# A change to a kernel

A Trainium2 kernel in raw Bass. Each change is traced through the code before it is run; then its result is given, and at the end why.

## The inputs

From the reference program:

~~~python
D_MODEL = 1024
BATCH = 1
SEQ = 256
DEPTH = 2
N_MIXERS = 2
RET_QK_DIM = 256
RET_HEADS = D_MODEL // RET_QK_DIM
RET_V_DIM = 2 * RET_QK_DIM
RET_QK = RET_HEADS * RET_QK_DIM
RET_V = RET_HEADS * RET_V_DIM
RET_CHUNK = 128
ROPE_BASE = 10000.0
DILATED_PAIRS = ((128, 1), (512, 4), (2048, 16))
ATT_GROUPS = 3
ATT_HEAD_DIM = 64
ATT_HEADS = D_MODEL // ATT_HEAD_DIM
ATT_GROUP_W = ATT_HEADS * ATT_HEAD_DIM
BAND_BLOCK = 128
NUM_BUCKETS = 32
MAX_DISTANCE = 2048
D_FF = ((8 * D_MODEL + 3 * 256 - 1) // (3 * 256)) * 256
DEEPNORM_ALPHA = (2 * DEPTH) ** 0.25
DEEPNORM_BETA = (8 * DEPTH) ** -0.25
LN_EPS = 1e-5
GN_EPS = 1e-5
D_MIX = D_MODEL
ATT_HEADS_2 = 8
ATT_HD = 64
D_ATT = ATT_HEADS_2 * ATT_HD
D_CONV = 256
CONV_GROUPS = 4
CONV_K = 31
D_RNN = 256
RNN_BLOCKS = 4
RNN_BD = D_RNN // RNN_BLOCKS
RNN_CONV_K = 4
RG_C = 8.0
Q_BLOCK = 128
EPS = 1e-6
Q0, Q1 = 0, D_ATT
K0, K1 = Q1, Q1 + D_ATT
V0, V1 = K1, K1 + D_ATT
F0, F1 = V1, V1 + ATT_HEADS_2
R0, R1 = C1, C1 + D_RNN
def setup_inputs(seed=0):
    out = dict(first_inputs(seed))
    for name, value in second_inputs(seed + 1).items():
        if name != "x":
            out[name + "_2"] = value
    return out
def setup_inputs(seed=0):
    import zlib
    import numpy as np
    out = dict(_drawn_inputs(seed))
    spreads = {}
    factors = {'rel_bias': 2.99,
     'norm1_g_2': 4.299,
     'conv_dw_b_2': 11.632,
     'conv_ln_g_2': 42.876,
     'conv_ln_b_2': 44.051,
     'rg_conv_b_2': 2.8,
     'rg_b_r_2': 24.07,
     'rg_b_i_2': 8.0,
     'norm2_g_2': 29.693,
     'final_g_2': 35.296}
    for name, (base, spread) in spreads.items():
        noise = np.random.default_rng([zlib.crc32(name.encode()), seed]).standard_normal(out[name].shape)
        drawn = base * np.exp(spread * noise) if base else spread * noise
        out[name] = __import__('jax').numpy.asarray(drawn.astype(out[name].dtype))
    for name, factor in factors.items():
        out[name] = (out[name] * factor).astype(out[name].dtype)
    return out
~~~

## The kernel

This version passes the check below. Parts that the changes do not touch are left out, as marked.

~~~python
from contextlib import ExitStack
import numpy as np
import concourse.bass as bass
from concourse import mybir
F32 = mybir.dt.float32
F32R = mybir.dt.float32r
U32 = mybir.dt.uint32
ACT = mybir.ActivationFunctionType
ALU = mybir.AluOpType
AX = mybir.AxisListType.X
P = 128
T = 256
D = 1024
DB = D // P
TILE = 1024
# ... lines 16 to 22 left out
BUCKETS, MAXD = 32, 2048
# ... lines 24 to 27 left out
NK, TOPK = 128, 16
# ... lines 29 to 35 left out
FFN_TILES = 6 * FU
ATT_TILES = 80
B2_TILES = 21 + 8 + 16 + 128 + 128
U_PICK, U_FREE = 56, 64
U_STEPS = 64
START = {"ret": 0, "ffn0": 64, "att": 64 + FFN_TILES, "ffn1": 64 + FFN_TILES + ATT_TILES}
# ... lines 42 to 47 stand in the diff
B_ORDER = [0, 5, 6, 1, 3, 2, 4] + [9 + j + 4 * m for j in range(4) for m in range(3)] + [7, 8]
PAIR = {"ret": 0, "ffn0": 8, "ffn1": 8 + FU, "b0": 8 + 2 * FU, "b1": 8 + 2 * FU + 64}
C_ID, C_ONE, C_J, C_MASK, C_IOTA, C_I16 = 0, 128, 256, 384, 512, 640
NCONST = 656
R_ROT, R_COS, R_SIN, R_D = 0, 128, 640, 1152
# ... lines 53 to 57 left out
NVEC = 276
def build(nc, stream, x_in, consts, ret_c, att_c, vecs, rg_w, keys, scratch, out):
    with ExitStack() as ctx:
# ... lines 61 to 65 left out
        xT = sb("xT", [DB, T])
        xh, xl = sb("xh", [DB, T], F32R), sb("xl", [DB, T], F32R)
        raw = sb("raw", [4, TILE])
        wh = [sb(f"wh{i}", [DB, P], F32R) for i in range(2)]
        wl = [sb(f"wl{i}", [DB, P], F32R) for i in range(2)]
        mh, ml = sb("mh", [4, T], F32R), sb("ml", [4, T], F32R)
        cst = sb("cst", [NCONST])
        vec = sb("vec", [NVEC])
# ... lines 74 to 79 left out
        ps = ctx.enter_context(nc.psum_tensor("ps", [P, 8, 512], F32))
        ps_a, ps_t, ps_x = ps[:, 0:4, :], ps[:, 4:6, :], ps[:, 6:8, :]
        acc = ps_a.rearrange("p a (b t) -> p (a b) t", b=2)
        def ar(off, *shape):
            n = int(np.prod(shape))
            v = arena[:, off:off + n]
            if len(shape) == 2:
                v = v.rearrange("p (a b) -> p a b", a=shape[0])
            elif len(shape) == 3:
                v = v.rearrange("p (a b c) -> p a b c", a=shape[0], b=shape[1])
            elif len(shape) == 4:
                v = v.rearrange("p (a b c d) -> p a b c d", a=shape[0], b=shape[1], c=shape[2])
            return v
        ident, ones = cst[:, C_ID:C_ID + P], cst[:, C_ONE:C_ONE + P]
        flip, tri = cst[:, C_J:C_J + P], cst[:, C_MASK:C_MASK + P]
# ... lines 95 to 100 stand in the diff
        x_rows = ar(8192, NC_T, D)
        rc = ar(8192, NRET)
        qk, vt, sg = ar(12288, 16, T), ar(16384, NC_T, RH * RV), ar(20480, RVB, T)
        ry, rt = ar(24576, RVB, T), ar(28672, 2, 512)
        sd, rsq = ar(29696, 2, 384), ar(30720, 4, T)
        rstat = ar(10880, 2, 2, T)
        fg, fu, fm = ar(8192, 2, 512), ar(9216, 2, 512), ar(10240, 2, 512)
        aq, ak, av = ar(8192, 24, T), ar(14336, 24, T), ar(20480, NC_T, G3 * D)
        ac = ar(26624, NATT)
        bv = ar(27904, G3, 384)
        bs = ar(2112, 2, G3, T)
        pr = ar(29056, 2, 1152)
        pt_s = ar(31360, 1152)
        ao = ar(0, DB, T)
        ast = ar(2048, 2, 8)
        q2, k2, v2 = ar(8192, 4, T), ar(9216, 4, T), ar(10240, NC_T, 512)
        fz = ar(11264, 6, T)
        ca, cg = ar(12800, 2, T), ar(13312, 2, T)
        cpad, cy = ar(13824, 2, T + 32), ar(14400, 2, T)
        xrp, xc = ar(14912, 2, T + 4), ar(15440, 2, T)
        gg, rr, ri = ar(15952, 2, T), ar(16464, 2, T), ar(16976, 2, T)
        la, aa, th, mu, bt, hs = (ar(17488 + 512 * i, 2, T) for i in range(6))
        csq, cstd = ar(20560, 2, T), ar(21072, 2, T)
        spw = ar(0, 8, 4)
        bd = ar(21632, 2, 2, P)
        p2, p2T, o2 = ar(22144, 2, 384), ar(22912, 384), ar(23296, DB, T)
        st2 = ar(25344, 2, 8)
        pq, pk = ar(8192, 16, T), ar(12288, 2, H2, P)
        sc = ar(28672, NC_T * H2, 2, P)
# ... lines 130 to 147 left out
        hid = ar(0, NK, T)
        o_rows = ar(8192, NC_T, D)
        raw_ready = [sem(f"raw_ready{i}") for i in range(4)]
        w_hi, w_lo, mm_done, evac = sem("w_hi"), sem("w_lo"), sem("mm_done"), sem("evac")
# ... lines 152 to 157 left out
        n_res, n_px, n_mean, n_cen, n_sq, n_psq, n_var, n_std, n_y, n_hi, n_lo = (
            sem(f"norm_{s}") for s in "residual pairs mean centred squares square_pairs variance std scaled "
            "hi lo".split())
# ... lines 161 to 166 left out
        a_s1, a_s, a_b, a_m1, a_m, a_e, a_p, a_t, a_tc, a_o, a_oc, a_hi, a_lo = (
            sem(f"att_{s}") for s in "scores1 scores biased max1 max exp probs turned turned_copied out out_copied hi lo".split())
# ... lines 169 to 185 left out
        NORMS = [("ln", "acc", V_LNG, V_LNB), ("ln", "acc", V_LNG + 8, V_LNB + 8),
# ... lines 187 to 190 left out
        res_before = [4 * sum(s is not None for _, s, _, _ in NORMS[:k]) for k in range(10)]
# ... lines 192 to 194 left out
        def acc_tiles(k):
            return [START["ffn0"], START["att"], START["ffn1"], START["b0"], 0,
                    START["b0"] + 29, START["b1"], START["b1"] + 29, TILES][k]
        @block.sync
        def _(sp):
            def load(slot, g):
                sp.dma_start(raw[:, slot, :], stream[bass.ds(g, 1), :, :].rearrange("a p n -> p (a n)")) \
# ... lines 202 to 224 stand in the diff
            pool.dma_start(vec[:, :], vecs).then_inc(const_in, 16)
            pool.dma_start(x_rows, x_in.rearrange("(c p) d -> p c d", p=P)).then_inc(x_in_s, 16)
            pool.wait_ge(x_turned, 1)
            pool.dma_start(rc, ret_c).then_inc(retc_in, 16)
            pool.wait_ge(n_lo, split_before[1])
# ... lines 230 to 247 left out
        def _(act):
            A = nc.scalar.activation
            steps = [0]
            def link(ins):
                steps[0] = steps[0] + 1
# ... lines 253 to 265 stand in the diff
                n = 0 if i is None else i
                act.wait_ge(mm_done, g + 1 + n * body)
                src = ps_t[0:rows, e % 2, 0:T] if src is None else src
                if back:
                    src = src.rearrange("p (c t) -> p c t", c=NC_T)[:, :, ::-1]
# ... lines 271 to 284 stand in the diff
                        hi(g0 + j + 2, i, 4)
                        evacuate(g0 + j, e0 + j, vT[:, j % 2, :], i=i, body=4)
            def one(ap, n):
                return ap[:, bass.ds(n, 1), :].rearrange("p a b -> p (a b)")
            def pair_hi(src, u, i=None, step=0, tile=0, body=0):
                n = 0 if i is None else i
                if tile:
                    act.wait_ge(mm_done, tile + n * body)
                s = 2 * (u % 2)
                A(mh[:, s:s + 2, :], src, ACT.Copy).then_inc(m_hi, 1)
            def norm(k):
                kind, source, gain, bias = NORMS[k]
                N = D
                if source == "acc":
                    act.wait_ge(mm_done, acc_tiles(k))
                    for h in range(2):
                        A(rows[:, 0, h, :], ps_a[:, 2 * h, :], ACT.Copy).then_inc(row_act, 1)
                for g in range(4):
                    if kind == "ln":
                        act.wait_ge(n_cen, 4 * ln_before[k] + g + 1)
                    elif NORMS[k][1] is not None:
# ... lines 306 to 308 left out
                    A(sq[:, 2 * g:2 * g + 2, :], xT[:, 2 * g:2 * g + 2, :], ACT.Square).then_inc(n_sq, 1)
                A(unused, ones[:, 0:1], ACT.Sqrt)
                act.wait_ge(n_var, k + 1)
                eps = V_EPS1 if kind == "ln" else V_EPS2
                A(std, ps_x[:, 1, 0:T], ACT.Sqrt, bias=vec[:, eps:eps + 1], scale=1.0 / N).then_inc(n_std, 1)
                for g in range(4 if k not in (3, 8) else 0):
# ... lines 315 to 323 stand in the diff
            hi(1)
            act.wait_ge(sp_abs, 1)
            A(spw[:, 2, :], spw[:, 1, :], ACT.Exp, scale=-1.0).then_inc(sp_exp, 1)
            act.wait_ge(x_turned, 1)
            for g in range(4):
                A(xT[:, 2 * g:2 * g + 2, :], acc[:, 2 * g:2 * g + 2, :], ACT.Copy).then_inc(x_copied, 1)
            act.wait_ge(x_copied, 4)
            A(xh[:, :, :], xT[:, :, :], ACT.Copy).then_inc(x_hi, 1)
            run(0, 0, 16, lambda n: one(qk, n))
            values(RET_V, RET_V, 16)
            run(RET_G, RET_G, 16, lambda n: one(sg, n), func=ACT.Silu)
            def ret_copy(h):
                act.wait_ge(r_y, h + 1)
                b0 = 4 * (h % 2)
                A(ry[:, 4 * h:4 * h + 4, :], acc[:, b0:b0 + 4, :], ACT.Copy).then_inc(r_yc, 1)
            ret_copy(0)
            ret_copy(1)
            for h in range(RH):
# ... lines 342 to 346 left out
                A(rstat[:, h % 2, 0, :], ps_t[:, 1, 0:T], ACT.Sqrt, bias=vec[:, V_EPS1:V_EPS1 + 1],
# ... lines 348 to 352 left out
            with act.Fori(0, 3) as i:
                for j in range(4):
                    hi(RET_O + j + 2, i, 4)
# ... lines 356 to 358 left out
            for j in range(12, 16):
                hi(RET_O + j + 2)
            norm(0)
            def ffn(k):
                name = f"ffn{k}"
                g0, e0, u0 = START[name], EV[name], PAIR[name]
                def a_tiles(g, e, u, i=None):
                    for j in range(4):
                        hi(g + j + 2, i, 12)
                        dst = (fg if j < 2 else fu)[:, u % 2, (j % 2) * T:(j % 2 + 1) * T]
                        evacuate(g + j, e + j, dst, ACT.Silu if j < 2 else ACT.Copy, i=i, body=12)
                def pair(u, tile, i=None):
                    n = 0 if i is None else i
# ... lines 372 to 375 left out
                with act.Fori(0, (FU - 1) // 2) as i:
                    A(unused, ones[:, 0:1], ACT.Silu)
                    for v in range(2):
                        b = g0 + 4 + 6 * v
                        a_tiles(b, e0 + 4 + 4 * v, v + 1, i)
                        hi(b + 4 + 2, i, 12)
                        pair(v + 1, b, i)
                        hi(b + 5 + 2, i, 12)
                b = g0 + FFN_TILES - 2
                hi(b + 2)
                hi(b + 3)
            ffn(0)
            norm(1)
            g0, e0 = START["att"], EV["att"]
            run(g0, e0, 8, lambda n: one(aq, n), scale=HD ** -0.5, back=True)
            act.wait_ge(b_vec, 1)
            for g in range(G3):
                A(bv[0:AH, g, :], ps_a[0:AH, g, 0:384], ACT.Copy).then_inc(b_vecc, 1)
            run(g0 + 8, e0 + 8, 16, lambda n: one(aq[:, 8:24, :], n), scale=HD ** -0.5, back=True)
            run(g0 + 24, e0 + 24, 24, lambda n: one(ak, n))
            values(g0 + 48, e0 + 48, 24)
            def exps1(h):
                s = h % 2
                act.wait_ge(a_m1, h + 1)
                A(pr[:, s, 0:768], pr[:, s, 0:768], ACT.Exp, bias=ast[:, s, 2:3],
# ... lines 401 to 407 left out
            def turned(h):
                s = h % 2
                act.wait_ge(a_t, h + 1)
                A(pt_s[:, 1024:1152], ps[:, 3 * s + 2, P:T], ACT.Copy).then_inc(a_tc, 1)
                A(pt_s[:, 0:512], ps[:, 6, :], ACT.Copy).then_inc(a_tc, 1)
                A(pt_s[:, 512:1024], ps[:, 7, :], ACT.Copy).then_inc(a_tc, 1)
            def outs(h):
                s, r = h % 2, 64 * (h % 2)
                act.wait_ge(a_o, h + 1)
                A(ao[r:r + HD, h // 2, :].rearrange("p (c t) -> p c t", c=NC_T),
                  ps[r:r + HD, 3 * s + 2, T:2 * T].rearrange("p (c t) -> p c t", c=NC_T)[:, :, ::-1],
                  ACT.Copy).then_inc(a_oc, 1)
                if s:
                    act.wait_ge(a_oc, h + 1)
                    A(xh[:, h // 2, :], ao[:, h // 2, :], ACT.Copy).then_inc(a_hi, 1)
# ... lines 423 to 435 left out
            for k in range(2):
# ... lines 437 to 446 left out
                def exps2(h):
# ... lines 448 to 451 left out
                    A(p2[:, s, 0:256], ps[:, s, 0:256], ACT.Exp, bias=st2[:, s, 2:3],
                      accum_out=st2[:, s, 4:5]).then_inc(act_step, 1)
                    A(p2[:, s, 256:384], ps[:, s, 256:384], ACT.Exp, bias=st2[:, s, 3:4],
                      accum_out=st2[:, s, 5:6]).then_inc(a_e, 1)
                    steps[0] += 1
                def turned2(h):
                    act.wait_ge(a_t, n0 + h + 1)
                    A(p2T, ps_x[:, 0, 0:384], ACT.Copy).then_inc(a_tc, 1)
                def out2(h):
                    r = 64 * (h % 2)
                    act.wait_ge(a_o, n0 + h + 1)
                    A(o2[r:r + HD, h // 2, :], ps_x[r:r + HD, 1, 0:T], ACT.Copy).then_inc(a_oc, 1)
                def heads_hi(j):
                    act.wait_ge(a_oc, n0 + 2 * j + 2)
                    A((mh[:, 1 + j, :] if j < 3 else xh[:, 3, :]), o2[:, j, :], ACT.Copy).then_inc(a_hi, 1)
                for p, m in enumerate(B_ORDER):
                    hi(g0 + p + 2)
                    dst, func, kw = dsts[m]
                    evacuate(g0 + p, e0 + p, dst, func, **kw)
                    j = (p - 9) // 3
                    if p == 1:
                        A(ident_r, ident, ACT.Copy).then_inc(mask_in, 1)
                        A(tri_r, tri, ACT.Copy).then_inc(mask_in, 1)
                        act.wait_ge(z_abs, k + 1)
                        link(A(fz[0:H2, 2, :], fz[0:H2, 1, :], ACT.Exp, scale=-1.0))
                        A(fz[0:H2, 3, :], fz[0:H2, 2, :], ACT.Ln, bias=ones[0:H2, 0:1]).then_inc(z_ln, 1)
                    elif p == 5:
                        act.wait_ge(rg_mm, k + 1)
                        for b in range(2):
                            c = 2 * k + b
                            A(rr[:, b, :], ps_a[:, 0, b * T:(b + 1) * T], ACT.Sigmoid,
                              bias=vec[:, V_BR + c:V_BR + c + 1]).then_inc(rg_sig, 1)
                            A(ri[:, b, :], ps_a[:, 1, b * T:(b + 1) * T], ACT.Sigmoid,
                              bias=vec[:, V_BI + c:V_BI + c + 1]).then_inc(rg_sig, 1)
# ... lines 486 to 506 left out
                A(xh[:, 6:8, :], o2[:, 6:8, :], ACT.Copy).then_inc(rg_hi, 1)
# ... lines 508 to 510 left out
                A(cstd[:, 0, :], ps_a[:, 3, T:2 * T], ACT.Sqrt, bias=vec[:, V_EPS2:V_EPS2 + 1],
                  scale=1.0 / 256).then_inc(cv_std, 1)
                act.wait_ge(cv_n, k + 1)
                for b in range(2):
                    c = 2 * k + b
                    A(o2[:, 4 + b, :], cy[:, b, :], ACT.Silu, scale=vec[:, V_CG + c:V_CG + c + 1],
                      bias=vec[:, V_CN + c:V_CN + c + 1]).then_inc(cv_o, 1)
                act.wait_ge(cv_o, 2 * k + 2)
                A(xh[:, 4:6, :], o2[:, 4:6, :], ACT.Copy).then_inc(cv_hi, 1)
                run(g0 + 21, e0 + 21, 8, lambda n: one(mix, n))
                norm(5 + 2 * k)
                gu, eu = g0 + 45, e0 + 45
                def keys_scored(j):
                    for c in range(NC_T):
                        act.wait_ge(p_s, 8 * k + 2 * j + c + 1)
                        A(sc[:, 8 * c + 2 * j:8 * c + 2 * j + 2, :, :],
                          ps_a[:, (2 * j + c) % 4, :].rearrange("p (a b c) -> p a b c", a=2, b=2), ACT.Copy) \
                            .then_inc(p_sc, 1)
                for q in range(16):
                    hi(g0 + 29 + q + 2)
# ... lines 531 to 542 stand in the diff
                A(ge, ge, ACT.Exp).then_inc(p_exp, 1)
                for j in range(U_PICK + 1, U_PICK + 4):
                    hi(gu + j + 2)
                    evacuate(gu + j, eu + j, hid[:, j, :], ACT.Gelu_apprx_tanh)
                act.wait_ge(p_t, k + 1)
                for c in range(NC_T):
                    A(pickT[:, 0:3, c * P:(c + 1) * P], ps_x[:, c, 0:384].rearrange("p (a b) -> p a b", a=3),
                      ACT.Copy).then_inc(p_tc, 1)
                for j in range(U_PICK + 4, U_FREE):
                    hi(gu + j + 2)
                    evacuate(gu + j, eu + j, hid[:, j, :], ACT.Gelu_apprx_tanh)
                def gate_rows(n):
# ... lines 555 to 557 left out
                    for j in range(4):
                        t = 4 * n + j
                        ins = A(gated[n % 3][:, j, :], oh[n % 2][:, j, :].bitcast(F32), ACT.Copy,
                                scale=gT[:, t:t + 1])
                    ins.then_inc(g_gated, 1)
                def late_hidden(n):
                    g, m, known = gu + U_FREE + n, U_FREE + n, 4 * n
                    act.wait_ge(mm_done, g + 1)
                    src = ps_t[:, (eu + m) % 2, 0:T]
                    if n:
                        if n >= 3:
                            act.wait_ge(g_late, (U_STEPS - 1) * k + n - 2)
                        A(raw_hid[n % 2][:, 0:known], src[:, 0:known], ACT.Gelu_apprx_tanh)
                    A(hid[:, m, known:T], src[:, known:T], ACT.Gelu_apprx_tanh).then_inc(evac, 1)
                def put_gates(n):
                    first = U_FREE + n + 1
                    act.wait_ge(g_mm, U_STEPS * k + n + 1)
                    if first < NK:
                        A(hid[:, first:NK, 4 * n:4 * n + 4],
                          ps_a[:, n % 4, :].rearrange("p (t m) -> p m t", t=4)[:, first:NK, :], ACT.Copy) \
# ... lines 578 to 580 left out
                for n in range(U_STEPS):
                    hi(gu + U_FREE + n + 2)
# ... lines 583 to 589 left out
                pair_hi(hid[:, 0:2, :], u0)
                pair_hi(hid[:, 2:4, :], u0 + 1)
                with act.Fori(0, 31) as i:
                    for j in range(4):
                        hi(gv + j + 2, i, 4)
                        if j % 2:
                            u = j // 2 + 2
                            pair_hi(hid[:, bass.ds(i * 4 + 2 * u, 2), :], u0 + u, i, 2, gv + j + 1, 4)
                for j in range(124, 128):
                    hi(gv + j + 2)
                norm(6 + 2 * k)
            for j in range(4):
                act.wait_ge(o_turned, j + 1)
                A(o_rows[:, j // 2, (j % 2) * 512:(j % 2 + 1) * 512], ps_a[:, j, :], ACT.Copy).then_inc(o_copied, 1)
        @block.vector
        def _(dve):
            V = nc.vector
            steps = [0]
            def link(ins, wait=True):
                steps[0] = steps[0] + 1
                ins.then_inc(dve_step, 1)
# ... lines 611 to 622 stand in the diff
                        lo(g0 + j + 2, i, 4)
            def pair_lo(src, u, i=None, step=0):
                n = 0 if i is None else i
                dve.wait_ge(m_hi, u + 1 + n * step)
                s = 2 * (u % 2)
                V.tensor_tensor(ml[:, s:s + 2, :], src, mh[:, s:s + 2, :].bitcast(F32), ALU.subtract) \
                    .then_inc(m_lo, 1)
            def norm(k):
                kind, source, gain, bias = NORMS[k]
                if source == "acc":
                    dve.wait_ge(mm_done, acc_tiles(k))
                    for h in range(2):
                        V.tensor_copy(rows[:, 1, h, :], ps_a[:, 2 * h + 1, :]).then_inc(row_dve, 1)
                elif source == "mix":
                    dve.wait_ge(evac, {2: EV["att"] + 80, 5: EV["b0"] + 29, 7: EV["b1"] + 29}[k])
                def pair_sum(g, dst, src, done):
                    V.tensor_tensor(dst[:, g, :], src[:, 2 * g, :], src[:, 2 * g + 1, :], ALU.add).then_inc(done, 1)
# ... lines 640 to 643 left out
                for g in range(4):
# ... lines 645 to 647 left out
                    if source is not None:
                        V.scalar_tensor_tensor(out=xT[:, b, :], in0=xT[:, b, :],
                                               scalar=ALPHA if kind == "ln" else 1.0, in1=src[:, b, :],
                                               op0=ALU.mult, op1=ALU.add).then_inc(n_res, 1)
                    if kind == "ln":
                        dve.wait_ge(n_res, res_before[k] + g + 1)
                        pair_sum(g, pair_x, xT, n_px)
                    elif g:
                        square_pair(g - 1)
                if kind == "ln":
                    dve.wait_ge(n_mean, ln_before[k] + 1)
                    for g in range(4):
                        b = slice(2 * g, 2 * g + 2)
                        V.scalar_tensor_tensor(out=xT[:, b, :],
                                               in0=ps_x[:, 0, 0:T].unsqueeze(1).to_broadcast([P, 2, T]),
                                               scalar=-1.0 / D, in1=xT[:, b, :], op0=ALU.mult, op1=ALU.add) \
# ... lines 664 to 666 left out
                square_pair(3)
                dve.wait_ge(n_std, k + 1)
                link(V.reciprocal(rstd, std))
                def rest(g):
                    dve.wait_ge(n_hi, split_before[k] + g + 1)
# ... lines 672 to 693 stand in the diff
                        rest(g - 1)
                if split:
                    rest(3)
# ... lines 697 to 703 stand in the diff
            lam = vec[:, V_LAM:V_LAM + 4]
            link(V.tensor_scalar(spw[:, 0, :], lam, -1.0, None, ALU.mult))
            V.tensor_tensor(spw[:, 1, :], spw[:, 0, :], lam, ALU.max).then_inc(sp_abs, 1)
            lo(0)
            lo(1)
# ... lines 709 to 722 left out
            V.tensor_tensor(xl[:, :, :], xT[:, :, :], xh[:, :, :].bitcast(F32), ALU.subtract).then_inc(x_lo, 1)
            def values(g0, v0, count, dst):
                def copy(n, j, i=None):
                    dve.wait_ge(v_turned, n + 1 + (0 if i is None else i * 4))
                    m = j if i is None else i * 4 + j
                    V.tensor_copy(dst[:, :, bass.ds(m * P, P)],
# ... lines 729 to 733 left out
                if count > 4:
                    with dve.Fori(0, count // 4 - 1) as i:
# ... lines 736 to 738 left out
                copy(v0 + count - 1, count - 1)
            run(0, 16)
# ... lines 741 to 762 left out
            def ret_centre(h):
                yh = ry[:, 4 * h:4 * h + 4, :]
                dve.wait_ge(r_mean, h + 1)
                V.scalar_tensor_tensor(out=yh, in0=ps_t[:, 0, 0:T].unsqueeze(1).to_broadcast([P, 4, T]),
# ... lines 767 to 782 left out
            with dve.Fori(0, 3) as i:
# ... lines 784 to 830 left out
            def att_max(h, c):
# ... lines 832 to 838 left out
                first, end, w = (0, 768, T) if c else (768, 1152, P)
# ... lines 840 to 853 left out
            def mixed_rest(src, count, first, end):
                dve.wait_ge(a_hi, count)
                V.tensor_tensor(xl[:, first:end, :], src[:, first:end, :], xh[:, first:end, :].bitcast(F32),
                                ALU.subtract).then_inc(a_lo, 1)
# ... lines 858 to 875 left out
            for k in range(2):
# ... lines 877 to 925 left out
                def heads_lo(j):
                    dve.wait_ge(a_hi, DB + 4 * k + j + 1)
                    high, low = (mh[:, 1 + j, :], ml[:, 1 + j, :]) if j < 3 else (xh[:, 3, :], xl[:, 3, :])
                    V.tensor_tensor(low, o2[:, j, :], high.bitcast(F32), ALU.subtract).then_inc(a_lo, 1)
                def mixed_lo(hi_done, lo_done, first):
                    dve.wait_ge(hi_done, k + 1)
                    b = slice(first, first + 2)
                    V.tensor_tensor(xl[:, b, :], o2[:, b, :], xh[:, b, :].bitcast(F32), ALU.subtract).then_inc(lo_done, 1)
# ... lines 934 to 953 left out
                V.tensor_tensor(decay_r[32:32 + H2, :], z[5], decay_r[0:H2, :].bitcast(F32), ALU.subtract)                     .then_inc(cum_done, 1)
# ... lines 955 to 1039 left out
                gu = g0 + 45
# ... lines 1041 to 1045 left out
                def count(ins):
# ... lines 1047 to 1053 left out
                for i in range(8):
                    pick[0] = 0
                    n = 8 * (i % 2) + 2 * (i // 2)
                    def tile():
                        so_far(i)
                        lo(g0 + 29 + at[0] + 2)
                        at[0] += 1
# ... lines 1061 to 1099 left out
                    for a in range(2):
                        count(V.max_index(ci[:, a, 8:16], sv[:, a, 8:16], cand2[:, a, :]))
                    count(V.tensor_tensor(ge[:, n:n + 2, :], sv, sv[:, :, 0:1].to_broadcast([P, 2, 16]),
                                          ALU.subtract))
                    tile()
                    count(V.tensor_single_scalar(cr[:, 0, :, :], ci, 4, ALU.logical_shift_right))
                    count(V.tensor_single_scalar(cr[:, 1, :, :], ci, 15, ALU.bitwise_and))
                    so_far(i)
                    count(V.tensor_copy(crf, cr))
# ... lines 1109 to 1119 left out
                assert at[0] <= 16 + U_PICK
                for j in range(at[0] - 16 + 2, U_PICK + 4):
                    lo(gu + j)
# ... lines 1123 to 1127 left out
                for j in range(U_PICK + 4, U_FREE + 2):
                    lo(gu + j)
# ... lines 1130 to 1138 left out
                def weigh(n):
# ... lines 1140 to 1143 left out
                    h = hid[:, 0:known, 4 * n:4 * n + 4]
                    V.tensor_tensor(h, h, ps_a[:, n % 4, :].rearrange("p (t m) -> p m t", t=4)[:, 0:known, :],
                                    ALU.mult).then_inc(g_mul, 1)
                def late_weigh(n):
                    dve.wait_ge(evac, e0 + 45 + U_FREE + n + 1)
                    dve.wait_ge(g_put, (U_STEPS - 1) * k + n)
                    h = hid[:, U_FREE + n, 0:4 * n]
# ... lines 1151 to 1153 left out
                for n in range(U_STEPS):
                    lo(gu + U_FREE + n + 2)
# ... lines 1156 to 1161 left out
                pair_lo(hid[:, 0:2, :], u0)
                pair_lo(hid[:, 2:4, :], u0 + 1)
                with dve.Fori(0, 31) as i:
                    for j in range(4):
                        lo(gv + j + 2, i, 4)
                        if j % 2:
                            u = j // 2 + 2
                            pair_lo(hid[:, bass.ds(i * 4 + 2 * u, 2), :], u0 + u, i, 2)
# ... lines 1170 to 1173 left out
        def _(pe):
            M = nc.tensor.matmul
            def passes(out_ap, parts_l, parts_r, first=True, last=True, skip=False):
                (lh, ll), (rh, rl) = parts_l, parts_r
                M(out_ap, lh, rh, start=first, stop=False, skip_group_check=skip)
# ... lines 1179 to 1195 stand in the diff
                wait_tile(b, i, body)
                pe.wait_ge(m_lo, u + 1 + (0 if i is None else i * ustep))
                s = 2 * (u % 2) + j
                for c in range(NC_T):
# ... lines 1200 to 1213 stand in the diff
                    pe.wait_ge(evac, e + 1 + (0 if i is None else i * 4))
                    if n >= 2:
                        pe.wait_ge(v_copied, n - 1 + (0 if i is None else i * 4))
                    for c in range(NC_T):
                        ins = nc.tensor.transpose(ps_x[:, n % 2, c * P:(c + 1) * P],
                                                  vT[:, (n - v0) % 2, c * P:(c + 1) * P], ident)
                    ins.then_inc(v_turned, 1)
                for j in range(4):
                    tile_a(g0 + j, e0 + j)
                    if j:
                        turn(v0 + j - 1)
                if count > 4:
                    with pe.Fori(0, count // 4 - 1) as i:
                        for j in range(4):
                            tile_a(g0 + 4 + j, e0 + 4 + j, i, 4, 4)
                            turn(v0 + 3 + j, i)
                turn(v0 + count - 1)
                pe.wait_ge(v_copied, v0 + count)
            def norm(k):
                kind, source, gain, bias = NORMS[k]
# ... lines 1234 to 1243 left out
                if kind == "ln":
                    for g in range(4):
                        pe.wait_ge(n_px, 4 * ln_before[k] + g + 1)
                        ins = M(ps_x[:, 0, 0:T], ones, pair_x[:, g, :], start=(g == 0), stop=(g == 3))
                    ins.then_inc(n_mean, 1)
                for g in range(4):
                    pe.wait_ge(n_psq, 4 * k + g + 1)
                    ins = M(ps_x[:, 1, 0:T], ones, pair_sq[:, g, :], start=(g == 0), stop=(g == 3))
# ... lines 1252 to 1254 left out
            for c in range(NC_T):
                for b in range(DB):
# ... lines 1257 to 1259 left out
            for j in range(4):
                tile_a(j, j)
            run(tile_a, 4, 4, 12)
            values(RET_V, RET_V, 0, 16)
            pe.wait_ge(retc_in, 16)
            for n in range(16):
                tile_a(RET_G + n, RET_G + n)
                if n % 2 == 0:
# ... lines 1268 to 1270 left out
                    for j in range(2):
                        ins = M(ps_x[:, b % 2, j * T:(j + 1) * T], rc[:, R_ROT:R_ROT + P], qk[:, 2 * b + j, :],
# ... lines 1273 to 1275 left out
            def ret_scores(h):
                if h >= 2:
                    pe.wait_ge(r_sd, h - 1)
                for j in range(2):
                    dst = ps_x[:, h % 2, 0:T] if j == 0 else ps_x[:, h % 2, T:T + P]
                    for b in range(2):
                        ins = M(dst, qk[:, 8 + 2 * h + b, j * P:(j + 1) * P], qk[:, 2 * h + b, j * P:T],
                                start=(b == 0), stop=(b == 1))
                ins.then_inc(r_s, 1)
            def ret_values(h):
# ... lines 1286 to 1288 left out
                for b in range(4):
                    c0 = h * RV + b * P
                    dst = acc[:, 4 * (h % 2) + b, :]
                    M(dst, vt[:, 0, c0:c0 + P], sd[:, h % 2, 0:T], start=True, stop=False)
# ... lines 1293 to 1376 left out
            for h in range(AH):
# ... lines 1378 to 1381 left out
                for g in range(G3):
                    dst = ps[:, 6 + g // 2, (g % 2) * T:(g % 2) * T + T]
                    nc.tensor.transpose(dst[:, 0:P], pr[:, s, 768 + g * P:768 + (g + 1) * P], ident)
                    nc.tensor.transpose(dst[:, P:T], pr[:, s, g * T:g * T + P], ident)
                for g in range(G3):
                    dst = ps[:, 7, T + g * P:T + (g + 1) * P] if g < 2 else ps[:, 3 * s + 2, P:T]
# ... lines 1388 to 1396 left out
                dst = ps[r:r + HD, 3 * s + 2, T:2 * T]
# ... lines 1398 to 1404 left out
            pe.wait_ge(a_lo, DB)
# ... lines 1406 to 1410 left out
            for k in range(2):
                g0, e0 = START[f"b{k}"], EV[f"b{k}"]
                n0, v0 = AH + H2 * k, 40 + 4 * k
                def rnn_gates():
                    pe.wait_ge(xc_done, k + 1)
                    pe.wait_ge(bd_in, 16 * (k + 1))
                    for m in range(2):
                        for b in range(2):
                            ins = M(ps_a[:, m, b * T:(b + 1) * T], bd[:, m, b, :], xc[:, b, :], start=True, stop=True)
# ... lines 1420 to 1426 left out
                def att2_scores(h):
# ... lines 1428 to 1437 left out
                    for c in (1, 0):
                        w = T if c else P
                        o = 0 if c else T
                        dst = ps[:, s, o:o + w]
                        M(dst, q2[r:r + HD, hp, c * P:(c + 1) * P], k2[r:r + HD, hp, 0:w], start=True, stop=False)
                        M(dst, decayed, decay_r[:, 0:w], start=False, stop=False)
                        ins = M(dst[:, w - P:w], ident_r, tri_r, start=False, stop=True)
# ... lines 1445 to 1453 left out
                def att2_out(h):
# ... lines 1455 to 1459 left out
                    dst = ps_x[r:r + HD, 1, 0:T]
                    M(dst, v2[:, 0, h * HD:(h + 1) * HD], p2T[:, 0:T], start=True, stop=False)
                    M(dst[:, P:T], v2[:, 1, h * HD:(h + 1) * HD], p2T[:, T:T + P], start=False, stop=True) \
                        .then_inc(a_o, 1)
                for p in range(21):
                    tile_a(g0 + p, e0 + p, norm=4 + 2 * k if p == 0 else None)
# ... lines 1466 to 1480 left out
                def conv_sum(src, ready, at, done):
                    pe.wait_ge(ready, k + 1)
                    for b in range(2):
                        ins = M(ps_a[:, 3, at:at + T], ones, src[:, b, :], start=(b == 0), stop=(b == 1))
                    ins.then_inc(done, 1)
                def tile_mixed(b, e, blocks=range(DB), first=0, last=DB - 1):
                    for c in blocks:
                        if c < 4:
                            pe.wait_ge(a_lo, DB + 4 * k + c + 1)
# ... lines 1490 to 1496 stand in the diff
                conv_sum(cy, cv_y, 0, cv_mean)
                for b in (21, 22):
                    wait_tile(g0 + b, None, 0)
                    wait_free(e0 + b, None, 0)
# ... lines 1501 to 1511 left out
                def key_scores(j):
                    pe.wait_ge(evac, e0 + 29 + 4 * j + 4)
                    pe.wait_ge(k_in, 16 * (k + 1))
                    for c in range(NC_T):
                        if j >= 2:
                            pe.wait_ge(p_sc, 8 * k + 2 * j + c - 3)
                        for h in (2 * j, 2 * j + 1):
                            for s in range(2):
                                o = (h % 2) * 256 + s * P
                                ins = M(ps_a[:, (2 * j + c) % 4, o:o + P], pq[:, 2 * h + s, c * P:(c + 1) * P],
                                        pk[:, s, h, :], start=True, stop=True)
                        ins.then_inc(p_s, 1)
                for q in range(16):
# ... lines 1525 to 1535 stand in the diff
                for c in range(NC_T):
                    for m, src in enumerate((ee[:, 0, :, :], ee[:, 1, :, :], ge)):
                        ins = nc.tensor.transpose(ps_x[:, c, m * P:(m + 1) * P],
                                                  src[:, 8 * c:8 * c + 8, :].rearrange("p h j -> p (h j)"), ident)
                ins.then_inc(p_t, 1)
                for j in range(U_PICK + 4, U_FREE):
                    tile_a(g0 + 45 + j, e0 + 45 + j)
                def gates(n):
# ... lines 1544 to 1549 left out
                    for j in range(4):
                        ins = M(ps_a[:, n % 4, j * P:(j + 1) * P], gated[n % 3][:, j, :],
                                oh[n % 2][:, 4 + j, :].bitcast(F32), start=True, stop=True)
                    ins.then_inc(g_mm, 1)
                for n in range(U_STEPS):
                    tile_a(g0 + 45 + U_FREE + n, e0 + 45 + U_FREE + n)
# ... lines 1556 to 1558 left out
                for j in range(4):
                    tile_b(gv + j, u0 + j // 2, j % 2, first=(j == 0))
                with pe.Fori(0, 31) as i:
                    for j in range(4):
                        tile_b(gv + 4 + j, u0 + 2 + j // 2, j % 2, i=i, body=4, ustep=2)
                norm(6 + 2 * k)
            for c in range(NC_T):
                for b in range(DB):
                    pe.wait_ge(n_y, 32 + b // 2 + 1)
                    ins = nc.tensor.transpose(ps_a[:, 2 * c + b // 4, (b % 4) * P:(b % 4 + 1) * P],
                                              yn[:, b, c * P:(c + 1) * P], ident)
# ... lines 1570 to 1597 left out
def bias_one_hots():
# ... lines 1599 to 1601 left out
    half = BUCKETS // 2
    d = np.maximum(delta, 1).astype(np.float32)
    large = half + (np.log(d / half) / np.float32(np.log(MAXD / half)) * half).astype(np.int32)
    bucket = np.where(delta < half, delta, np.minimum(large, BUCKETS - 1))
# ... lines 1606 to 1684 left out
~~~

## The check

Each version is built for the chip and then run in the instruction-level simulator with its race detector on. The run must end, and the outputs must be finite and agree with the reference within bounds. A version can fail by a data race, a semaphore race, a deadlock, NaN or inf, wrong values, a read of memory that it has not written, or a refusal by the build. The simulator fills memory that was never written with NaN and refuses most reads of bytes that still belong to an earlier tile.

## Change 1, to the kernel above

~~~diff
--- before.py
+++ after.py
@@ -42,6 +42,16 @@
 START["b0"] = START["ffn1"] + FFN_TILES
 START["b1"] = START["b0"] + B2_TILES
 TILES = START["b1"] + B2_TILES
+WHOLE = {START[f"b{k}"] + p for k in range(2) for p in (5, 8, 11, 14, 17, 20)}
+WHOLE |= {START[f"b{k}"] + 29 + x for k in range(2) for x in range(8, 16 + U_PICK) if x % 4 == 3}
+SPLIT = [b for b in range(TILES) if b not in WHOLE]
+SPLITS_BEFORE = [0]
+for b in range(TILES):
+    SPLITS_BEFORE.append(SPLITS_BEFORE[-1] + (b not in WHOLE))
+def half(b):
+    return SPLITS_BEFORE[b] % 2
+def splits_in(b, body):
+    return SPLITS_BEFORE[b + body] - SPLITS_BEFORE[b] if body else 0
 EV = {"ret": 0, "ffn0": 48, "att": 48 + 4 * FU, "ffn1": 48 + 4 * FU + 80}
 EV["b0"] = EV["ffn1"] + 4 * FU
 EV["b1"] = EV["b0"] + 173
@@ -95,6 +105,7 @@
         iota, iota16 = cst[:, C_IOTA:C_IOTA + P], cst[:, C_I16:C_I16 + 16]
         mix, sq, yn = ar(0, DB, T), ar(2048, DB, T), ar(4096, DB, T)
         rows = ar(0, NC_T, 2, 512)
+        yn_of = lambda k: ar(16384, DB, T) if k in (5, 7) else yn
         pair_x, pair_sq = ar(4096, 4, T), ar(5120, 4, T)
         std, rstd = ar(6144, T), ar(6400, T)
         vT = ar(7168, 2, T)
@@ -202,23 +213,35 @@
                     .then_inc(raw_ready[slot], 16)
             for g in range(4):
                 load(g, g)
+            def free(b, i=None, body=0):
+                n = 0 if i is None else i
+                if b - 4 in WHOLE:
+                    sp.wait_ge(mm_done, b - 3 + n * body)
+                else:
+                    sp.wait_ge(w_lo, SPLITS_BEFORE[b - 4] + 1 + n * splits_in(b - 4, body))
             def one_by_one(first, sources):
                 for b, g in enumerate(sources, first):
-                    sp.wait_ge(w_lo, b - 3)
+                    free(b)
                     load(b % 4, g)
-            def in_order(first, end):
-                a, z = (first + 3) // 4, end // 4
-                one_by_one(first, range(first, 4 * a))
-                with sp.Fori(a, z) as i:
-                    for s in range(4):
-                        sp.wait_ge(w_lo, i * 4 + (s - 3))
-                        load(s, i * 4 + s)
-                one_by_one(4 * z, range(4 * z, end))
+            def in_order(first, end, body=4):
+                a = (first + 3) // 4 * 4
+                n = (end - a) // body
+                one_by_one(first, range(first, a))
+                with sp.Fori(0, n) as i:
+                    for s in range(body):
+                        free(a + s, i, body)
+                        load(s % 4, i * body + (a + s))
+                one_by_one(a + n * body, range(a + n * body, end))
+            def three_mixers(g0):
+                one_by_one(g0, [g0 + j for j in B_ORDER])
+                one_by_one(g0 + 21, range(g0 + 21, g0 + 25))
+                in_order(g0 + 25, g0 + 41)
+                in_order(g0 + 41, g0 + 41 + 64, 8)
             in_order(4, START["b0"])
-            one_by_one(START["b0"], [START["b0"] + j for j in B_ORDER])
-            in_order(START["b0"] + 21, START["b1"])
-            one_by_one(START["b1"], [START["b1"] + j for j in B_ORDER])
-            in_order(START["b1"] + 21, TILES)
+            three_mixers(START["b0"])
+            in_order(START["b0"] + 105, START["b1"])
+            three_mixers(START["b1"])
+            in_order(START["b1"] + 105, TILES)
         @block.gpsimd
         def _(pool):
             pool.dma_start(cst[:, :], consts).then_inc(const_in, 16)
@@ -253,13 +276,13 @@
                 ins.then_inc(act_step, 1)
                 act.wait_ge(act_step, steps[0])
             def hi(b, i=None, body=0):
-                if i is None and b >= TILES:
+                if i is None and b >= TILES or b in WHOLE:
                     return
                 n = 0 if i is None else i
                 act.wait_ge(raw_ready[b % 4], 16 * (b // 4 + 1) + n * (4 * body))
                 if b >= 2:
-                    act.wait_ge(mm_done, (b - 1) + n * body)
-                A(wh[b % 2][:, :, :], raw[:, b % 4, :].rearrange("p (a b) -> p a b", a=DB), ACT.Copy) \
+                    act.wait_ge(mm_done, SPLIT[SPLITS_BEFORE[b] - 2] + 1 + n * body)
+                A(wh[half(b)][:, :, :], raw[:, b % 4, :].rearrange("p (a b) -> p a b", a=DB), ACT.Copy) \
                     .then_inc(w_hi, 1)
             def evacuate(g, e, dst, func=ACT.Copy, i=None, body=0, ebody=0, scale=1.0, bias=None,
                          src=None, rows=P, back=False):
@@ -271,14 +294,14 @@
                     dst = dst.rearrange("p (c t) -> p c t", c=NC_T)
                 kw = {} if bias is None else {"bias": bias}
                 A(dst, src, func, scale=scale, **kw).then_inc(evac, 1)
-            def run(g0, e0, count, dst, **kw):
+            def run(g0, e0, count, dst, body=4, **kw):
                 func = kw.get("func", ACT.Copy)
-                with act.Fori(0, count // 4) as i:
+                with act.Fori(0, count // body) as i:
                     if func != ACT.Copy:
                         A(unused, ones[:, 0:1], func)
-                    for j in range(4):
-                        hi(g0 + j + 2, i, 4)
-                        evacuate(g0 + j, e0 + j, dst(i * 4 + j), i=i, body=4, **kw)
+                    for j in range(body):
+                        hi(g0 + j + 2, i, body)
+                        evacuate(g0 + j, e0 + j, dst(i * body + j), i=i, body=body, **kw)
             def values(g0, e0, count):
                 with act.Fori(0, count // 4) as i:
                     for j in range(4):
@@ -315,9 +338,9 @@
                     act.wait_ge(n_y, 4 * k + g + 1)
                     if kind == "ln":
                         for b in (2 * g, 2 * g + 1):
-                            ins = A(xh[:, b, :], yn[:, b, :], ACT.Identity, bias=vec[:, bias + b:bias + b + 1])
+                            ins = A(xh[:, b, :], yn_of(k)[:, b, :], ACT.Identity, bias=vec[:, bias + b:bias + b + 1])
                     else:
-                        ins = A(xh[:, 2 * g:2 * g + 2, :], yn[:, 2 * g:2 * g + 2, :], ACT.Copy)
+                        ins = A(xh[:, 2 * g:2 * g + 2, :], yn_of(k)[:, 2 * g:2 * g + 2, :], ACT.Copy)
                     ins.then_inc(n_hi, 1)
             act.wait_ge(const_in, 32)
             hi(0)
@@ -531,12 +554,12 @@
                     evacuate(g0 + 29 + q, e0 + 29 + q, pq[:, q, :])
                     if q in (4, 8, 12):
                         keys_scored(q // 4 - 1)
-                for q in range(4):
+                for q in range(8):
                     hi(gu + q + 2)
                     evacuate(gu + q, eu + q, hid[:, q, :], ACT.Gelu_apprx_tanh)
                     if q == 0:
                         keys_scored(3)
-                run(gu + 4, eu + 4, U_PICK - 4, lambda n: one(hid[:, 4:U_PICK, :], n), func=ACT.Gelu_apprx_tanh)
+                run(gu + 8, eu + 8, U_PICK - 8, lambda n: one(hid[:, 8:U_PICK, :], n), body=8, func=ACT.Gelu_apprx_tanh)
                 hi(gu + U_PICK + 2)
                 evacuate(gu + U_PICK, eu + U_PICK, hid[:, U_PICK, :], ACT.Gelu_apprx_tanh)
                 act.wait_ge(pick_step, 8 * PICK_STEPS * (k + 1))
@@ -611,12 +634,12 @@
                 if wait:
                     dve.wait_ge(dve_step, steps[0])
             def lo(b, i=None, body=0):
-                if i is None and b >= TILES:
+                if i is None and b >= TILES or b in WHOLE:
                     return
                 n = 0 if i is None else i
-                dve.wait_ge(w_hi, b + 1 + n * body)
-                V.tensor_tensor(wl[b % 2][:, :, :], raw[:, b % 4, :].rearrange("p (a b) -> p a b", a=DB),
-                                wh[b % 2][:, :, :].bitcast(F32), ALU.subtract).then_inc(w_lo, 1)
+                dve.wait_ge(w_hi, SPLITS_BEFORE[b] + 1 + n * splits_in(b, body))
+                V.tensor_tensor(wl[half(b)][:, :, :], raw[:, b % 4, :].rearrange("p (a b) -> p a b", a=DB),
+                                wh[half(b)][:, :, :].bitcast(F32), ALU.subtract).then_inc(w_lo, 1)
             def run(g0, count):
                 with dve.Fori(0, count // 4) as i:
                     for j in range(4):
@@ -672,22 +695,22 @@
                     b = slice(2 * g, 2 * g + 2)
                     if kind == "ln":
                         for c in (2 * g, 2 * g + 1):
-                            ins = V.scalar_tensor_tensor(out=xl[:, c, :], in0=yn[:, c, :],
+                            ins = V.scalar_tensor_tensor(out=xl[:, c, :], in0=yn_of(k)[:, c, :],
                                                          scalar=vec[:, bias + c:bias + c + 1],
                                                          in1=xh[:, c, :].bitcast(F32),
                                                          op0=ALU.add, op1=ALU.subtract)
                     else:
-                        ins = V.tensor_tensor(xl[:, b, :], yn[:, b, :], xh[:, b, :].bitcast(F32), ALU.subtract)
+                        ins = V.tensor_tensor(xl[:, b, :], yn_of(k)[:, b, :], xh[:, b, :].bitcast(F32), ALU.subtract)
                     ins.then_inc(n_lo, 1)
                 split = k not in (3, 8)
                 for g in range(4):
                     for b in (2 * g, 2 * g + 1):
-                        ins = V.scalar_tensor_tensor(out=yn[:, b, :], in0=xT[:, b, :],
+                        ins = V.scalar_tensor_tensor(out=yn_of(k)[:, b, :], in0=xT[:, b, :],
                                                      scalar=vec[:, gain + b:gain + b + 1], in1=rstd,
                                                      op0=ALU.mult, op1=ALU.mult)
                         if k == 3:
                             link(ins)
-                            ins = V.tensor_scalar(xT[:, b, :], yn[:, b, :], vec[:, bias + b:bias + b + 1], None,
+                            ins = V.tensor_scalar(xT[:, b, :], yn_of(k)[:, b, :], vec[:, bias + b:bias + b + 1], None,
                                                   ALU.add)
                     ins.then_inc(n_y, 1)
                     if split and g:
@@ -697,7 +720,7 @@
                 dve.wait_ge(n_y, 4 * (k + 1))
                 if kind == "ln" and split:
                     for b in range(DB):
-                        link(V.tensor_scalar(xT[:, b, :], yn[:, b, :], vec[:, bias + b:bias + b + 1], None,
+                        link(V.tensor_scalar(xT[:, b, :], yn_of(k)[:, b, :], vec[:, bias + b:bias + b + 1], None,
                                              ALU.add), wait=(b == DB - 1))
             dve.wait_ge(const_in, 32)
             V.tensor_tensor(head_rows[:, :], ident[:, 0:H2], ident[:, 32:32 + H2], ALU.add).then_inc(rows_in, 1)
@@ -1179,17 +1202,26 @@
                 M(out_ap, lh, rl, start=False, stop=False, skip_group_check=skip)
                 return M(out_ap, ll, rh, start=False, stop=last, skip_group_check=skip)
             def wait_tile(b, i, body):
-                pe.wait_ge(w_lo, b + 1 + (0 if i is None else i * body))
+                pe.wait_ge(w_lo, SPLITS_BEFORE[b] + 1 + (0 if i is None else i * splits_in(b, body)))
             def wait_free(e, i, ebody):
                 if e >= 2:
                     pe.wait_ge(evac, e - 1 + (0 if i is None else i * ebody))
             def tile_a(b, e, i=None, body=0, ebody=0, norm=None):
+                if b in WHOLE:
+                    pe.wait_ge(raw_ready[b % 4], 16 * (b // 4 + 1) + (0 if i is None else i * (4 * body)))
+                    wait_free(e, i, ebody)
+                    y = yn if (b - START["b0"]) % B2_TILES < 29 else yn_of(5)
+                    for c in range(DB):
+                        ins = M(ps_t[:, e % 2, 0:T], raw[:, b % 4, c * P:(c + 1) * P], y[:, c, :],
+                                start=(c == 0), stop=(c == DB - 1))
+                    ins.then_inc(mm_done, 1)
+                    return
                 wait_tile(b, i, body)
                 wait_free(e, i, ebody)
                 for c in range(DB):
                     if norm is not None and c % 2 == 0:
                         pe.wait_ge(n_lo, split_before[norm] + c // 2 + 1)
-                    ins = passes(ps_t[:, e % 2, 0:T], (wh[b % 2][:, c, :], wl[b % 2][:, c, :]),
+                    ins = passes(ps_t[:, e % 2, 0:T], (wh[half(b)][:, c, :], wl[half(b)][:, c, :]),
                                  (xh[:, c, :], xl[:, c, :]), c == 0, c == DB - 1)
                 ins.then_inc(mm_done, 1)
             def tile_b(b, u, j, first=False, last=False, i=None, body=0, ustep=0):
@@ -1200,14 +1232,14 @@
                     t = slice(c * P, (c + 1) * P)
                     for h in range(2):
                         ins = passes(ps_a[:, 2 * h + c, :], (mh[:, s, t], ml[:, s, t]),
-                                     (wh[b % 2][:, 4 * h:4 * h + 4, :].rearrange("p a b -> p (a b)"),
-                                      wl[b % 2][:, 4 * h:4 * h + 4, :].rearrange("p a b -> p (a b)")),
+                                     (wh[half(b)][:, 4 * h:4 * h + 4, :].rearrange("p a b -> p (a b)"),
+                                      wl[half(b)][:, 4 * h:4 * h + 4, :].rearrange("p a b -> p (a b)")),
                                      first, last, skip=True)
                 ins.then_inc(mm_done, 1)
-            def run(tile, g0, e0, count):
-                with pe.Fori(0, count // 4) as i:
-                    for j in range(4):
-                        tile(g0 + j, e0 + j, i, 4, 4)
+            def run(tile, g0, e0, count, body=4):
+                with pe.Fori(0, count // body) as i:
+                    for j in range(body):
+                        tile(g0 + j, e0 + j, i, body, body)
             def values(g0, e0, v0, count):
                 def turn(n, i=None):
                     e = e0 + n - v0
@@ -1490,7 +1522,7 @@
                         else:
                             pe.wait_ge(cv_lo if c < 6 else rg_lo, k + 1)
                         at, (rh, rl) = (1 + c, (mh, ml)) if c < 3 else (c, (xh, xl))
-                        ins = passes(ps_t[:, e % 2, 0:T], (wh[b % 2][:, c, :], wl[b % 2][:, c, :]),
+                        ins = passes(ps_t[:, e % 2, 0:T], (wh[half(b)][:, c, :], wl[half(b)][:, c, :]),
                                      (rh[:, at, :], rl[:, at, :]), c == first, c == last)
                     if last in blocks:
                         ins.then_inc(mm_done, 1)
@@ -1525,11 +1557,11 @@
                     tile_a(g0 + 29 + q, e0 + 29 + q, norm=5 + 2 * k if q == 0 else None)
                     if q in (4, 8, 12):
                         key_scores(q // 4 - 1)
-                for q in range(4):
+                for q in range(8):
                     tile_a(g0 + 45 + q, e0 + 45 + q)
                     if q == 0:
                         key_scores(3)
-                run(tile_a, g0 + 49, e0 + 49, U_PICK - 4)
+                run(tile_a, g0 + 53, e0 + 53, U_PICK - 8, 8)
                 for j in range(U_PICK, U_PICK + 4):
                     tile_a(g0 + 45 + j, e0 + 45 + j)
                 pe.wait_ge(p_e, k + 1)
~~~

### Trace

1. Hunks in order.
- Tables `WHOLE`, `SPLIT`, `SPLITS_BEFORE`, `half`, `splits_in`: tile numbers only.
- `yn_of(k)`: the normed rows of k = 5, 7 move to arena 16384..18432; others stay at 4096..6144.
- SP: `free` waits on `mm_done` or `w_lo`; `in_order` gets a body; `three_mixers` splits the ranges.
- ACT `hi`: skips whole tiles, picks `wh[half(b)]`, new `mm_done` count; `run` gets a body.
- ACT and DVE `norm`: read and write `yn_of(k)`.
- ACT U tiles: 8 unrolled, then body 8.
- DVE `lo`: skip, `half`, new `w_hi` count.
- PE: `wait_tile`, a whole branch in `tile_a` (F32 `raw` times F32 `y`), `half` in `tile_b` and the mixed tiles, `run` with a body, 8 unrolled and then 48.

2. Numbers. D_FF = 2816, which is 22 blocks of 128; the definition of `FU` is not printed, and FU = 11 fits. `FFN_TILES` = 66, so b0 = 64+66+80+66 = 276. `B2_TILES` = 301, so b1 = 577 and TILES = 878. Whole tiles of b0: 281, 284, 287, 290, 293, 296, then 305+x for x = 11, 15, ..., 71, that is 316, 320, ..., 376. That is 6+16 = 22. For b1: 582..597 by three, then 617, 621, ..., 677.

3. SP, b0. `in_order(301, 317)`: a = 304, n = 3, tiles 304..315 in the loop, frees 300..311, no whole tile among them, and `splits_in` = 4. Tile 316 is single and frees 312. `in_order(317, 381, 8)`: a = 320, n = 7, tiles 320..375. Base frees are 316..323. Do s = 0 and s = 4 stay whole on each trip? 316+8i ends at 364 and 320+8i at 368, both in the set. Base 317 counts 317..324 less 320 and 324, so 6; base 323 counts 323..330 less 324 and 328, also 6. The tail 376..380 frees 372..376 singly. `in_order(381, 577)` starts its loop at 384 with frees from 380, past the last whole tile.

4. SP, b1, where the start is 1 mod 4. `in_order(602, 618)`: a = 604, n = 3, frees 600..611; 616 and 617 are single. `in_order(618, 682, 8)`: a = 620, n = 7, tiles 620..675, base frees 616..623. Whole at s = 1 (617) and s = 5 (621), last trip 665 and 669, both in the set. The other bases count 6. Slots: `load(s % 4, ...)` with a a multiple of 4 gives b % 4. Every tile is loaded once, in order.

5. Is a raw slot overwritten while PE reads it? Tile 320's load waits `mm_done >= 317`, which is tile 316 complete. The increment sits on the last matmul, and the Trainium skill's TensorE page says matmuls complete in program order. For a split tile, `w_lo` comes after DVE's subtraction, which itself waited for ACT's `w_hi`. The slot has no early reuse.

6. PE's new wait `raw_ready[b % 4] >= 16 * (b // 4 + 1) + i * 4 * body`: body 8 gives 32 per trip, two loads of a slot. The next load of the slot is issued only after `mm_done` of this tile, so no increment of a later load can meet this wait.

7. ACT `hi` in the body-8 run. Bases are gu+10..gu+17, x = 26..33. Skipped: x = 27, 31, then +8 up to 67, 71. x = 26 waits for the split two before it, x = 24. x = 28 waits for 25. x = 33 waits for 30; on the last trip x = 73 needs split tile 70, and 30+40 = 70. The `+ n * body` on `mm_done` is right since whole tiles also increment it. Parity: each trip has six splits, so `half` is the same on every trip. The four-tile and twelve-tile loops hold no whole tile and are even too.

8. The first `hi` after a whole tile: b = g0+22 has split predecessors g0+21 and g0+19, so it waits `mm_done >= g0+20`. wh of the same half belonged to g0+19. Closed. DVE `lo` waits `SPLITS_BEFORE[b] + 1`, which is exactly the number of `hi` increments through b; its wl half is freed by the same chain through `w_hi`.

9. Can the engines wait in a cycle? Before evacuating tile t, ACT issues `hi(t+2)`, which waits at most for tile t done. Tile t needs `evac` of t-2 and its own weights, split earlier, or raw alone when whole. The load of t+2 needs t-2 freed. For whole t-2 that is its matmul, which needs only raw and the evacuation of t-4. No edge points forward.

10. Evacuation counts. ACT: 8 singles, then 6 trips of 8 into `hid[:, 8:56]`, last index 47. PE: `run(tile_a, g0 + 53, e0 + 53, 48, 8)` with ebody 8, gives g0+53..g0+100; then U_PICK..U_PICK+3 starts at g0+101. The banks `e % 2` keep parity. Base whole tiles x = 27, 31 repeat every 8. DVE's U tiles are unrolled through `at[0]`, and a skipped `lo` changes no pick count.

11. Does PE see y before it is written? p = 0 waits all four `n_lo` of norm 4+2k; each `rest(g)` waits `n_hi`, which waits `n_y`. The first whole tile is p = 5, after that. For the keys, q = 0 waits norm 5+2k and the first whole x is 11. The selection `(b - START["b0"]) % B2_TILES < 29` gives `yn` for p ≤ 20 and 16384 for x ≥ 11, in both blocks (301 mod 301 = 0).

12. Value: is y the whole operand? For the non-ln kind, xh = Copy(yn) and xl = yn - xh, no bias, so y is xh+xl. The NORMS lines for 4..7 are left out, but eps and the `split` handling point to the RMS kind. The weights were hi+lo of raw; `raw[:, b % 4, c * P:(c + 1) * P]` is the same block c as `(a b)`. Both operands are F32 in SBUF, 256 columns into one bank; first start, last stop. Legal.

13. Does 4096..6144 live through p = 20? Printed mixer buffers start at 8192, `vT` at 7168 apart; `mix` is 0..2048, `sq` 2048..4096. `pair_sq` at 5120 is written in norm 5 only after DVE's `evac` wait of e0+29, past all those tiles. Where `ident_r`, `tri_r` and `decay_r` live is not printed; their rewrite at each k and the use of `mh[:, 1 + j]` suggest slot 0 of mh/ml.

14. Does 16384..18432 live through x = 71? hid rows 16..23 would destroy the old yn, hence the move. Rows 0..63 end at 16384. Row 64 is written by `late_hidden(0)` after `mm_done` of its own tile, later than x = 71. pq ends at 12288, pk at 14336, sc starts at 28672. The old occupants gg, rr, ri, la and aa are dead once the mixed tiles are evacuated, which DVE waits for. The pick scratch (`sv`, `ci`, `cand2`, `ee`, `ge`) is declared in lines left out; row 56 = 14336 suggests its start, its end is unseen. That remains open.

15. Weighing: slot, semaphore and parity counts all agree, at both alignments and on last trips. The riskiest new access is PE's late read of `yn_of(5)` at 16384 during the picks; against hid it is closed by `late_hidden`'s `act.wait_ge(mm_done, g + 1)`, against the pick scratch only unseen lines can close it. The forecast is a pass.

Verdict before the run: it passes the check (chance of passing: 80 in 100).

### Result

The version passed the check. It also gave the right result on a Trainium2 chip.

## Why change 1 passed

A near version failed with a data race:

~~~text
RaceCondition: Single-core race (core 0)
WRITE(raw) without proper synchronization with prior op READ(raw) which is Activation instruction #1815, but this WRITE is only synchronized with Activation instructions through #1813. The current op is SDMA packets on HWDGE queue of SP (qSPDynamicHW) engines 0,1,2,3,4,5,6,7,8,9,10,11,12,13,14,15 (#608 on engine 0).
Prior Instruction I-3744 : ACT Activation wait:S[mm_done]>=R[Activation_tmp_3741] out=[dt.float32r@wh0_set:[[1024, 128], [1, 1024]]] in=[dt.float32@raw_set:[[4096, 128], [1, 1024]], 0, 1, 0] func=ActivationFunctionType.Copy  update:S[w_hi]++1
[cut]
~~~

From that version to this one:

~~~diff
--- before.py
+++ after.py
@@ -235,5 +235,6 @@
             def three_mixers(g0):
                 one_by_one(g0, [g0 + j for j in B_ORDER])
-                in_order(g0 + 21, g0 + 41)
+                one_by_one(g0 + 21, range(g0 + 21, g0 + 25))
+                in_order(g0 + 25, g0 + 41)
                 in_order(g0 + 41, g0 + 41 + 64, 8)
             in_order(4, START["b0"])
~~~

A `Fori` wait in `free` advances by a constant `splits_in(b - 4, body)`. It is exact only if every trip's window but the last's, starting at the freed tile, holds the same number of split tiles. The code decides this.

In the near version, `in_order(g0 + 21, g0 + 41)` for b1 (start 577) has a = 600, so its base frees are 596 to 599. Tile 597 is whole, so `splits_in(596, 4)` is 3, although the windows from 600 on hold 4. Slot 0 is exact on trips 0 and 1. On trip 2 the load of tile 608 waits for the split count through 603, while the slot holds 604.

The message fits: a `WRITE(raw)` from the SP queue is ordered with ACT only through #1813, and the copy that reads raw is #1815. That #608 is tile 608 is likely, not stated. In b0 the base there is 296, itself whole, so its wait uses `mm_done` and stays sound.

`one_by_one(g0 + 21, range(g0 + 21, g0 + 25))` issues 598 to 601 with exact single waits. `in_order(g0 + 25, g0 + 41)` then frees 600 to 611, with no whole tile in any window. In the body-8 loops every window has two whole and six split tiles, at both alignments.

The trace in hindsight. The forecast was right. Steps 3 and 4 decided it: they walked the frees for both block starts, and step 4 has b1's "frees 600..611". They did not walk the single loads 598..603 before that loop. The near version issues only 598 and 599 singly and already has 600 and 601 in its loop. Nor did they say why the loop must start later.

Step 8 is false in "The first `hi` after a whole tile: b = g0+22". After whole g0+20 it is g0+21, whose split predecessors are g0+19 and g0+18, so it waits `mm_done >= g0+19`, the completion of g0+18. The numbers given for g0+22 itself are right.

Step 2's FU, step 12's norm kind and step 13's mh slot were inferred. Step 14 left the pick scratch open; the pass shows no conflict in the simulator.

To carry over. When a loop's semaphore wait advances by a constant taken from a table at its first trip, check that each trip's window but the last's, starting at the tile being freed rather than the one loaded, has the same count, for every alignment at which the loop is built.
